# A change to a kernel

A Trainium2 kernel in raw Bass. Each change is traced through the code before it is run; then its result is given, and at the end why.

## The inputs

From the reference program:

~~~python
D_MODEL = 1024
BATCH = 1
SEQ = 1024
DEPTH = 1
MLA_HEADS = 8
QK_NOPE = 64
QK_ROPE = 32
V_HEAD = 64
Q_LORA = 256
KV_LORA = 128
ROPE_THETA = 10000.0
Q_BLOCK = 128
MLA_WIDTH = MLA_HEADS * V_HEAD
RWKV_HEADS = 8
RWKV_HEAD = 64
RWKV_WIDTH = RWKV_HEADS * RWKV_HEAD
DECAY_LORA = 64
A_LORA = 64
GATE_LORA = 128
GN_EPS = 64e-5
N_BRANCHES = 2
MIX_WIDTH = MLA_WIDTH + RWKV_WIDTH
FFN_HIDDEN = 2816
CONV_WIDTH = 3
NORM_EPS = 1e-6
MLA_COLS = Q_LORA + KV_LORA + QK_ROPE
RWKV_COLS = 3 * RWKV_WIDTH + A_LORA + 2 * DECAY_LORA + 2 * GATE_LORA
GATE_COLS = N_BRANCHES * D_MODEL
IN_COLS = MLA_COLS + RWKV_COLS + GATE_COLS
GLA_HEADS = 4
GLA_DK = 64
GLA_DV = 128
GLA_QK_WIDTH = GLA_HEADS * GLA_DK
GLA_WIDTH = GLA_HEADS * GLA_DV
GATE_RANK = 16
GATE_NORMALIZER = 16.0
CHUNK = 64
CONV_WIDTH_2 = D_MODEL // 2
CONV_GROUPS = 8
CONV_K = 3
MIX_WIDTH_2 = GLA_WIDTH + CONV_WIDTH_2
D_FF = int(math.ceil(8 * D_MODEL / 3 / 256) * 256)
COL_Q = GLA_QK_WIDTH
COL_K = GLA_QK_WIDTH
def setup_inputs(seed=0):
    out = dict(first_inputs(seed))
    for name, value in second_inputs(seed + 1).items():
        if name != "x":
            out[name + "_2"] = value
    return out
def setup_inputs(seed=0):
    import zlib
    import numpy as np
    out = dict(_drawn_inputs(seed))
    spreads = {}
    factors = {'q_a_norm_g': 8.0,
     'kv_a_norm_g': 8.0,
     'qn_norm_g': 8.0,
     'qr_norm_g': 8.0,
     'kn_norm_g': 8.0,
     'kr_norm_g': 8.0,
     'w2': 57.617,
     'ln_x_b': 14.53,
     'ffn_conv_b': 4.086,
     'b_gate_2': 8.0,
     'gla_norm_g_2': 24.45,
     'norm2_g_2': 5.06,
     'norm_f_g_2': 8.028,
     'a0': 6.959,
     'k_k': 5.621,
     'k_a': 5.123,
     'ln_x_g': 5.934,
     'norm_ffn_g': 2.739}
    for name, (base, spread) in spreads.items():
        noise = np.random.default_rng([zlib.crc32(name.encode()), seed]).standard_normal(out[name].shape)
        drawn = base * np.exp(spread * noise) if base else spread * noise
        out[name] = __import__('jax').numpy.asarray(drawn.astype(out[name].dtype))
    for name, factor in factors.items():
        out[name] = (out[name] * factor).astype(out[name].dtype)
    return out
~~~

## The kernel

This version passes the check below. Parts that the changes do not touch are left out, as marked.

~~~python
from contextlib import ExitStack
import math
import numpy as np
import concourse.bass as bass
from concourse import mybir
F32 = mybir.dt.float32
I32 = mybir.dt.int32
ACT = mybir.ActivationFunctionType
ALU = mybir.AluOpType
AX = mybir.AxisListType
P = 128
S = 1024
D = 1024
NT = S // P
FF = 2816
NF = FF // P
EPS = 1e-6
GN_EPS = 64e-5
EH = math.exp(-0.5)
SCALE = 1.0 / math.sqrt(96.0)
CONST = ["ident", "SU", "IU", "SL", "IL", "DU", "DL", "OU", "OL", "BD", "TCF", "TCB", "TRI", "REST"]
COLS = [("col", 2), ("invf", 16)]
PCOLS = [("g_mix", 8), ("g_qa", 2), ("g_kva", 1), ("mup", 16), ("mun", 16), ("bg", 16), ("g_ffn", 8),
# ... lines 24 to 45 left out
    def __init__(self, sem):
        self.sem, self.n, self.q, self.seen = sem, 0, [], {}
    def wait(self, *toks):
        for t in toks:
            if t is None:
                continue
            if isinstance(t, list):
                self.wait(*t)
            elif self.seen.get(id(t[0]), 0) < t[1]:
                self.seen[id(t[0])] = t[1]
                self.q.append(lambda e, t=t: e.wait_ge(t[0], t[1]))
    def do(self, fn, *toks):
        self.wait(*toks)
        self.n += 1
        self.q.append(lambda e: fn(e).then_inc(self.sem, 1))
        return (self.sem, self.n)
    def quiet(self, fn, *toks):
        self.wait(*toks)
        self.q.append(lambda e: fn(e))
    def run(self, e):
        for f in self.q:
            f(e)
class Slot:
    def __init__(self, sem, ap=None):
        self.sem, self.n, self.ap, self.free = sem, 0, ap, None
    def dma(self, eng, out, in_, *toks):
        eng.wait(*toks)
        self.n += 16
        eng.q.append(lambda e: e.dma_start(out, in_).then_inc(self.sem, 16))
        return (self.sem, self.n)
def interleave(*gens):
    gens = list(gens)
    while gens:
        for g in list(gens):
            try:
                next(g)
            except StopIteration:
                gens.remove(g)
class K:
    pass
def program(nc, a, out):
    ctx = ExitStack()
    with ctx:
        nsem = [0]
        def sem(name):
            return ctx.enter_context(nc.semaphore(name))
        def sb(name, n):
            return ctx.enter_context(nc.sbuf_tensor(name, [P, n], F32))
        PE, VE, AE, GE, SP = [Eng(sem(f"s_{n}")) for n in ("pe", "ve", "ae", "ge", "sp")]
        def slot(ap=None):
            nsem[0] += 1
            return Slot(sem(f"d{nsem[0]}"), ap)
        X = sb("X", 8192)
        W = sb("W", 4096)
        W1 = sb("W1", 2052)
        NCST = len(CONST) * P + 18
        CS = sb("CS", NCST)
        NPC = sum(n for _, n in PCOLS)
        PC = sb("PC", NPC)
        SM = sb("SM", 1024)
        OTB = sb("OTB", 512)
        def region(st, name, n, dt=F32):
            return st.enter_context(nc.sbuf_tensor(name, [P, n], dt))[:, :]
        FR = mybir.dt.float32r
        room = ExitStack()
        HT, AR, EX = [region(room, n, w) for n, w in (("HT", 8192), ("AR", 22528), ("EX", 4096))]
        ps = ctx.enter_context(nc.psum_tensor("ps", [P, 8, 512], F32))
# ... lines 113 to 120 left out
        def v3(ap, k):
            return ap.rearrange("p (a b) -> p a b", a=k)
        def bc(ap, k):
            return ap.unsqueeze(1).broadcast_to([P, k, ap.shape[1]])
        def bl(ap, k):
            return ap.unsqueeze(2).broadcast_to([P, ap.shape[1], k])
# ... lines 127 to 148 left out
        def release(b, tok, n=1):
            for i in range(n):
                bank_free[b + i] = tok
                bank_held[b + i] = False
        ring = [slot(W[:, i * 1024:(i + 1) * 1024]) for i in range(4)]
        ring_at = [0]
        def load_w(src, n=1024):
            r = ring[ring_at[0] % 4]
            ring_at[0] += 1
            t = r.dma(SP, r.ap[:, 0:n], src, r.free)
            r.free = None
            return r, t
        def mm(o, l, r, start, stop, *toks, mark=False, lax=False):
            f = lambda e: e.matmul(o, l, r, start=start, stop=stop, **({"skip_group_check": True} if lax else {}))
            if mark:
                return PE.do(f, *toks)
            PE.quiet(f, *toks)
        def tr(o, i, *toks, mark=False):
            f = lambda e: e.transpose(o, i, ident)
            if mark:
                return PE.do(f, *toks)
            PE.quiet(f, *toks)
        def act(o, i, f, *toks, **kw):
            return AE.do(lambda e: e.activation(o, i, f, **kw), *toks)
        def tt(o, x, y, op, *toks, eng=None):
            return (eng or VE).do(lambda e: e.tensor_tensor(o, x, y, op), *toks)
        def ts(o, x, s1, s2, o1, o2, *toks, eng=None):
            if s2 is None:
                return (eng or VE).do(lambda e: e.tensor_scalar(o, x, s1, None, o1), *toks)
            return (eng or VE).do(lambda e: e.tensor_scalar(o, x, s1, s2, o1, o2), *toks)
        def stt(o, x, s, y, o1, o2, *toks):
            return VE.do(lambda e: e.scalar_tensor_tensor(out=o, in0=x, scalar=s, in1=y, op0=o1, op1=o2), *toks)
        def red(o, x, *toks, op=ALU.add):
            return VE.do(lambda e: e.tensor_reduce(o, x, AX.X, op), *toks)
        def recip(o, x, *toks):
            return VE.do(lambda e: e.reciprocal(o, x), *toks)
        def cp(eng, o, x, *toks):
            if eng is AE:
                return act(o, x, ACT.Copy, *toks)
            return eng.do(lambda e: e.tensor_copy(o, x), *toks)
        def memset(eng, o, v, *toks):
            return eng.do(lambda e: e.memset(o, v), *toks)
        def last(eng):
            return (eng.sem, eng.n) if eng.n else None
        def all_done():
            return [last(e) for e in (PE, VE, AE, GE)]
        def sm(at, n):
            return SM[:, at:at + n]
        def rstd(o, n, eps, *toks):
            t = ts(o, o, 1.0 / n, eps, ALU.mult, ALU.add, *toks)
            t = act(o, o, ACT.Sqrt, t)
            return recip(o, o, t)
        def transposes(xs, k0, *toks):
            b, fr = acquire()
            for j in range(4):
                tp = tr(ps[:, b, j * P:(j + 1) * P], xs[:, (k0 + j) * P:(k0 + j + 1) * P], fr, *toks, mark=(j == 3))
            return b, tp
        def norm_rows(t, xs, *toks):
            xt = X[:, t * D:(t + 1) * D]
            ss = sm(t, 1)
            tq = act(xs, xt, ACT.Square, *toks, accum_out=ss)
            tq = rstd(ss, D, EPS, tq)
            return ts(xs, xt, ss, None, ALU.mult, None, tq)
# ... lines 212 to 226 left out
        def bg_step():
            if bg[0] is not None and next(bg[0], "end") == "end":
                bg[0] = None
        def need(tok_h, h):
            while isinstance(tok_h, dict) and h not in tok_h:
                assert bg[0] is not None
                bg_step()
            return tok_h[h]
        def start_norm(gain, free):
            ready, tok_h = {}, {}
            tmp = [W1[:, 0:1024], W1[:, 1024:2048]]
            nt = v3(OTB[:, :], 4)
            def run():
                fr = [free, free]
                nt_free = free
                while 0 not in ready:
                    yield
                cur = norm_rows(0, tmp[0], ready[0], free)
                yield
                for t in range(NT):
                    nxt = None
                    if t + 1 in ready:
                        nxt = norm_rows(t + 1, tmp[(t + 1) % 2], ready[t + 1], fr[(t + 1) % 2])
                    for h in range(2):
                        b, tp = transposes(tmp[t % 2], 4 * h, cur)
                        hi, lo = [v3(q, 8)[:, 4 * h:4 * h + 4, t * P:(t + 1) * P] for q in (HH, HL)]
                        te = tt(nt, v3(ps[:, b, :], 4), bl(gain[:, 4 * h:4 * h + 4], P), ALU.mult, tp, nt_free)
                        release(b, te)
                        th = act(hi, nt, ACT.Copy, te, free)
                        nt_free = tt(lo, nt, hi.bitcast(F32), ALU.subtract, th)
                        if t % 4 == 3 and h == 1:
                            tok_h[t // 4] = nt_free
                        if h == 0:
                            yield
                    fr[t % 2] = tp
                    yield
                    if nxt is None and t < NT - 1:
                        while t + 1 not in ready:
                            yield
                        nxt = norm_rows(t + 1, tmp[(t + 1) % 2], ready[t + 1], fr[(t + 1) % 2])
                        yield
                    cur = nxt
            bg[0] = run()
            return ready, tok_h
        HT3 = v3(HT[:, :], 8)
        def feat(src, ncol, tok_h, HT3):
            r, tw = load_w(src)
            w3 = v3(r.ap, 8)
            res = []
            for h in range(2):
                b, fr = acquire()
                for k in range(8):
                    tk = mm(ps[0:ncol, b, :], w3[:, k, 0:ncol], HT3[:, k, h * 512:(h + 1) * 512],
                            k == 0, k == 7, tw, tok_h[h], fr, mark=(k == 7))
                res.append((b, tk))
            r.free = tk
            return res
        xsl = [slot() for _ in range(NT)]
        t_x = [xsl[t].dma(SP, X[:, t * D:(t + 1) * D], a["x"][t * P:(t + 1) * P, :]) for t in range(NT)]
        A = 0
        MC = AR[:, 0:3328]
        CQT = AR[:, 3328:5376]
        CKT = AR[:, 5376:6400]
        WUQ = AR[:, 6400:7936]
        WUKV = AR[:, 7936:8960]
        Q = AR[:, 8960:15104]
        WM = AR[:, 15104:18432]
        tmpn = [AR[:, 18432:19456], AR[:, 19456:20480]]
        s_m = slot()
        t_wm = s_m.dma(SP, v3(WM, 8), a["w_mla"])
        t_wm = s_m.dma(SP, v3(WUQ, 2), a["w_uq"].rearrange("(k p) n -> p k n", p=P))
        t_wm = s_m.dma(SP, WUKV, a["w_ukv"])
        GB = AR[:, 20480:20480 + 192]
        t_wm = s_m.dma(SP, GB[:, 0:64], a["qn_norm_g"].partition_broadcast(P).rearrange("p a n -> p (a n)"))
        t_wm = s_m.dma(SP, GB[:, 64:96], a["qr_norm_g"].partition_broadcast(P).rearrange("p a n -> p (a n)"))
        t_wm = s_m.dma(SP, GB[:, 96:160], a["kn_norm_g"].partition_broadcast(P).rearrange("p a n -> p (a n)"))
        t_wm = s_m.dma(SP, GB[:, 160:192], a["kr_norm_g"].partition_broadcast(P).rearrange("p a n -> p (a n)"))
        POS = AR[:, 20672:20680].bitcast(I32)
        t_wm = s_m.dma(SP, POS, a["pos"])
        AE.wait(t_cst)
        VE.wait(t_cst)
        t_h = norm_first(pc["g_mix"], t_x, tmpn, HT)
        g_d = a["g_d"]
        gst = [slot(W1[:, 512 * i:512 * i + 512]) for i in range(4)]
        def gates_gen():
            i = 0
            for n in range(16):
                r, tw = load_w(a["w_g"][n])
                w3 = v3(r.ap, 8)
                for h in range(2):
                    b, fr = acquire()
                    for k in range(8):
                        tk = mm(ps[:, b, :], w3[:, k, :], HT3[:, k, h * 512:(h + 1) * 512], k == 0, k == 7, tw, t_h[h],
                                fr, mark=(k == 7))
                    r.free = tk
                    st_ = gst[i % 4]
                    te = act(st_.ap, ps[:, b, :], ACT.Sigmoid, tk, st_.free, bias=pc["bg"][:, n:n + 1])
                    release(b, te)
                    st_.free = st_.dma(GE, g_d[n, h], st_.ap, te, st_.free)
                    i += 1
                    yield
        gates = gates_gen()
        def run_gates(n):
            for _ in range(n):
                next(gates, None)
        MC3 = v3(MC, 8)
        WM3 = v3(WM, 8)
        for t in range(NT):
            b, fr = acquire()
            for k in range(8):
                tk = mm(ps[:, b, 0:416], HT3[:, k, t * P:(t + 1) * P], WM3[:, k, :], k == 0, k == 7, t_h[t // 4], t_wm, fr,
                        mark=(k == 7))
            te = cp(AE, MC3[:, t, :], ps[:, b, 0:416], tk)
            release(b, te)
        t_mc = te
        tk_m = tk
        run_gates(4)
        SQ = WM
        SQ3 = v3(SQ, 8)
        tq = tt(SQ, MC, MC, ALU.mult, t_mc, tk_m)
        ss = v3(sm(16, 24), 3)
        tq1 = red(ss[:, 0, :], SQ3[:, :, 0:256], tq)
        tq2 = red(ss[:, 1, :], SQ3[:, :, 256:384], tq)
        tq3 = red(ss[:, 2, :], SQ3[:, :, 384:416], tq)
        ts(ss[:, 0, :], ss[:, 0, :], 1.0 / 256, EPS, ALU.mult, ALU.add, tq1)
        ts(ss[:, 1, :], ss[:, 1, :], 1.0 / 128, EPS, ALU.mult, ALU.add, tq2)
        tq = ts(ss[:, 2, :], ss[:, 2, :], 1.0 / 32, EPS, ALU.mult, ALU.add, tq3)
        tq = act(sm(16, 24), sm(16, 24), ACT.Sqrt, tq)
        tq = recip(sm(16, 24), sm(16, 24), tq)
        tn = None
        for i, (lo, hi) in enumerate(((0, 256), (256, 384), (384, 416))):
            tn = tt(MC3[:, :, lo:hi], MC3[:, :, lo:hi], bl(ss[:, i, :], hi - lo), ALU.mult, tq)
        CQ3 = v3(CQT, 2)
        for t in range(NT):
            b, fr = acquire()
            for j in range(3):
                tk = tr(ps[:, b, j * P:(j + 1) * P], MC3[:, t, j * P:(j + 1) * P], tn, fr, mark=(j == 2))
            te = tt(CQ3[:, :, t * P:(t + 1) * P], v3(ps[:, b, 0:256], 2), bl(pc["g_qa"], P), ALU.mult, tk)
            te = ts(CKT[:, t * P:(t + 1) * P], ps[:, b, 256:384], pc["g_kva"], None, ALU.mult, None)
            release(b, te)
        t_cT = te
        POSF = sm(40, 8)
        ANG, COS, SIN, TMP = [AR[:, 20700 + 128 * i:20828 + 128 * i] for i in range(4)]
        tr0 = cp(VE, POSF, POS, t_wm)
        tr0 = tt(v3(ANG, 8), bl(POSF, 16), bc(cst["invf"], 8), ALU.mult, tr0)
        MAGIC = 12582912.0
        tr0 = ts(TMP, ANG, 1.0 / (2 * math.pi), MAGIC, ALU.mult, ALU.add, tr0)
        tr0 = ts(TMP, TMP, -MAGIC, None, ALU.add, None, tr0)
        C1 = 6.28125
        C2 = float(np.float32(int((2 * math.pi - C1) * 2 ** 20) / 2 ** 20))
        C3 = 2 * math.pi - C1 - C2
        for c in (C1, C2, C3):
            tr0 = stt(ANG, TMP, -c, ANG, ALU.mult, ALU.add, tr0)
        LIM = 3.1415925
        tr0 = ts(ANG, ANG, LIM, -LIM, ALU.min, ALU.max, tr0)
        tr1 = stt(TMP, ANG, -1.0, ANG, ALU.mult, ALU.max, tr0)
        tr1 = ts(TMP, TMP, -1.0, math.pi / 2, ALU.mult, ALU.add, tr1)
        act(SIN, ANG, ACT.Sin, tr0)
        t_rope = act(COS, TMP, ACT.Sin, tr1)
        Q4 = Q.rearrange("p (t h d) -> p t h d", t=8, h=8)
        Q3 = v3(Q, 8)
        KV3 = v3(X[:, :], 8)
        KV4 = X[:, :].rearrange("p (t h d) -> p t h d", t=8, h=8)
        WUQ3 = v3(WUQ, 2)
        for t in range(NT):
            for hh in range(2):
                b, fr = acquire()
                for k in range(2):
                    tk = mm(ps[:, b, 0:384], CQ3[:, k, t * P:(t + 1) * P], WUQ3[:, k, hh * 384:(hh + 1) * 384],
                            k == 0, k == 1, t_cT, fr, mark=(k == 1))
                te = cp(AE, Q3[:, t, hh * 384:(hh + 1) * 384], ps[:, b, 0:384], tk)
                release(b, te)
                b, fr = acquire()
                tk = mm(ps[:, b, :], CKT[:, t * P:(t + 1) * P], WUKV[:, hh * 512:(hh + 1) * 512], True, True, fr,
                        t_cT, mark=True)
                tv = cp(VE, KV3[:, t, hh * 512:(hh + 1) * 512], ps[:, b, :], tk, last(GE))
                release(b, tv)
        t_q, t_kv = te, tv
        s_v = slot()
        for h in range(8):
            t_vd = s_v.dma(GE, a["v_d"][h].rearrange("p (t n) -> p t n", t=8), KV4[:, :, h, 64:128], t_kv)
        run_gates(5)
        SQ = AR[:, 0:4096]
        SQn = SQ.rearrange("p (t h d) -> p t h d", t=8, h=8)
        ssq = [v3(sm(64 + 64 * i, 64), 8) for i in range(3)]
        KR = AR[:, 21300:21556]
        KR3 = v3(KR, 8)
        tkr = tt(KR3, MC3[:, :, 384:416], bc(GB[:, 160:192], 8), ALU.mult, tn, t_wm)
        PE_t = last(PE)
        g3 = lambda ap, o: ap.rearrange("p t h d -> p (t h) d")
        tq = tt(g3(SQn, 0), g3(Q4[:, :, :, 0:64], 0), g3(Q4[:, :, :, 0:64], 0), ALU.mult, t_q, t_kv, tkr, PE_t)
        tq = red(sm(64, 64), g3(SQn, 0), tq)
        SQr = SQ[:, 0:2048].rearrange("p (g d) -> p g d", d=32)
        tq = tt(SQr, g3(Q4[:, :, :, 64:96], 0), g3(Q4[:, :, :, 64:96], 0), ALU.mult, tq)
        tq = red(sm(128, 64), SQr, tq)
        tq = tt(g3(SQn, 0), g3(KV4[:, :, :, 0:64], 0), g3(KV4[:, :, :, 0:64], 0), ALU.mult, tq)
        tq = red(sm(192, 64), g3(SQn, 0), tq)
        ts(sm(64, 64), sm(64, 64), 1.0 / 64, EPS, ALU.mult, ALU.add, tq)
        ts(sm(128, 64), sm(128, 64), 1.0 / 32, EPS, ALU.mult, ALU.add, tq)
        tq = ts(sm(192, 64), sm(192, 64), 1.0 / 64, EPS, ALU.mult, ALU.add, tq)
        tq = act(sm(64, 192), sm(64, 192), ACT.Sqrt, tq)
        run_gates(5)
        tq = recip(sm(64, 192), sm(64, 192), tq)
        qn, qr, kn = g3(Q4[:, :, :, 0:64], 0), g3(Q4[:, :, :, 64:96], 0), g3(KV4[:, :, :, 0:64], 0)
        t1 = tt(qn, qn, bl(sm(64, 64), 64), ALU.mult, tq)
        t2 = tt(qr, qr, bl(sm(128, 64), 32), ALU.mult, tq)
        t3 = tt(kn, kn, bl(sm(192, 64), 64), ALU.mult, tq)
        t1 = tt(qn, qn, bc(GB[:, 0:64], 64), ALU.mult, t1)
        t2 = tt(qr, qr, bc(GB[:, 64:96], 64), ALU.mult, t2)
        t3 = tt(kn, kn, bc(GB[:, 96:160], 64), ALU.mult, t3)
        RA, RB, RC, RD = [AR[:, 1024 * i:1024 * (i + 1)] for i in range(4)]
        def rotate(a4, b4, shp, tok):
            c4, s4 = COS, SIN
            if shp == "q":
                c4 = v3(COS, 8).unsqueeze(2).broadcast_to([P, 8, 8, 16])
                s4 = v3(SIN, 8).unsqueeze(2).broadcast_to([P, 8, 8, 16])
                w = [r.rearrange("p (t h d) -> p t h d", t=8, h=8) for r in (RA, RB, RC, RD)]
            else:
                c4, s4 = v3(COS, 8), v3(SIN, 8)
                w = [v3(r[:, 0:128], 8) for r in (RA, RB, RC, RD)]
            m0 = tt(w[0], a4, c4, ALU.mult, tok, t_rope)
            m1 = tt(w[1], b4, s4, ALU.mult, tok)
            m2 = tt(w[2], b4, c4, ALU.mult, tok)
            m3 = tt(w[3], a4, s4, ALU.mult, tok)
            tt(a4, w[0], w[1], ALU.subtract, m3)
            return tt(b4, w[2], w[3], ALU.add, m3)
        tkr = rotate(KR3[:, :, 0:16], KR3[:, :, 16:32], "k", t3)
        t_qf = rotate(Q4[:, :, :, 64:80], Q4[:, :, :, 80:96], "q", tkr)
        QT = [AR[0:96, 15104 + 1024 * i:16128 + 1024 * i] for i in range(2)]
        KT = [AR[0:96, 17152 + 1024 * i:18176 + 1024 * i] for i in range(2)]
        K96 = [v3(AR[:, 19200 + 768 * i:19968 + 768 * i], 8) for i in range(2)]
        oa_d = a["oa_d"]
        start_att = [t_qf, last(PE)]
        k_free = [None, None]
        t_kr = [cp(VE, K96[i][:, :, 64:96], KR3, start_att) for i in range(2)]
        s_qt = [slot(), slot()]
        q_out = [None, None]
        for h in range(8):
            s_ = h % 2
            K3 = K96[s_]
            tc = [cp(GE, K3[:, :, 0:64], KV4[:, :, h, 0:64], start_att, k_free[s_]), t_kr[s_]]
            toks = []
            for (dst, src) in ((QT[s_], lambda t: Q4[:, t, h, :]), (KT[s_], lambda t: K3[:, t, :])):
                for g in range(2):
                    b, fr = acquire()
                    for j in range(4):
                        tk = tr(ps[0:96, b, j * P:(j + 1) * P], src(4 * g + j), tc, start_att, fr, mark=(j == 3))
                    te = cp(AE if g else VE, dst[:, g * 512:(g + 1) * 512], ps[0:96, b, :], tk, q_out[s_])
                    release(b, te)
                    toks.append(te)
            k_free[s_] = tk
            s_qt[s_].dma(SP, a["qk_d"][h, 0], QT[s_], toks)
            q_out[s_] = s_qt[s_].dma(SP, a["qk_d"][h, 1], KT[s_])
        t_mla = [t_vd] + q_out
        def attention(start):
            QT = [HT[0:96, 2048 * i:2048 * i + 1024] for i in range(2)]
            KT = [HT[0:96, 2048 * i + 1024:2048 * i + 2048] for i in range(2)]
            VH = [v3(HT[:, 4096 + 512 * i:4608 + 512 * i], 8) for i in range(2)]
            PB = [HT[:, 5120 + 1024 * i:6144 + 1024 * i] for i in range(2)]
            OP = HT[:, 7168:8192]
            PT = [W1[:, 1024 * i:1024 * (i + 1)] for i in range(2)]
            s_h = [slot(), slot()]
            h_tok, h_free = {}, [None, None]
            s_oa = slot()
            att = {}
            pb_free, pt_free = [None, None], [None, None]
            fr_o = {"op": None, "ot": None}
            def load(h):
                x = h % 2
                s_h[x].dma(SP, QT[x], a["qk_d"][h, 0], start, h_free[x])
                s_h[x].dma(SP, KT[x], a["qk_d"][h, 1])
                h_tok[h] = s_h[x].dma(SP, VH[x], a["v_d"][h].rearrange("p (t n) -> p t n", t=8))
            def a_scores(i):
                h, q = divmod(i, 8)
                b, fr = acquire(2)
                for j in range(2):
                    tk = mm(ps[:, b + j, :], QT[h % 2][:, q * P:(q + 1) * P], KT[h % 2][:, j * 512:(j + 1) * 512],
                            True, True, h_tok[h], fr, mark=(j == 1))
                m, nb, rs = sm(256 + i % 4, 1), sm(264 + i % 4, 1), sm(272 + i % 4, 1)
                src = ps[:, b:b + 2, :].rearrange("p a b -> p (a b)")
                tm = red(m, src, tk, op=ALU.max)
                tm = ts(nb, m, -SCALE, None, ALU.mult, None, tm)
                te = act(PB[i % 2], src, ACT.Exp, tm, pb_free[i % 2], bias=nb, scale=SCALE, accum_out=rs)
                release(b, te, 2)
                att[i] = te
            def a_transp(i):
                b, fr = acquire(2)
                for j in range(8):
                    tk = tr(ps[:, b + j // 4, (j % 4) * P:(j % 4 + 1) * P], PB[i % 2][:, j * P:(j + 1) * P],
                            att[i], fr, mark=(j in (3, 7)))
                    if j == 3:
                        tk0 = tk
                pb_free[i % 2] = tk
                t0 = cp(AE, PT[i % 2][:, 0:512], ps[:, b, :], tk0, pt_free[i % 2])
                t1 = cp(AE, PT[i % 2][:, 512:1024], ps[:, b + 1, :], tk, pt_free[i % 2])
                release(b, t0)
                release(b + 1, t1)
                att[i] = [att[i], t0, t1]
            def a_pv(i):
                h, q = divmod(i, 8)
                b, fr = acquire()
                for j in range(8):
                    tk = mm(ps[:, b, 0:64], PT[i % 2][:, j * P:(j + 1) * P], VH[h % 2][:, j, :], j == 0, j == 7,
                            att[i], fr, mark=(j == 7))
                pt_free[i % 2] = tk
                if q == 7:
                    h_free[h % 2] = tk
                rs = sm(272 + i % 4, 1)
                tq = recip(rs, rs, att[i])
                dst = v3(OP, 8)[:, q, (h % 2) * 64:(h % 2) * 64 + 64]
                te = ts(dst, ps[:, b, 0:64], rs, None, ALU.mult, None, tq, tk, fr_o["op"])
                release(b, te)
                if i % 16 == 15:
                    pr = h // 2
                    for g in range(2):
                        b, fr = acquire()
                        for j in range(4):
                            tk = tr(ps[:, b, j * P:(j + 1) * P], OP[:, (4 * g + j) * P:(4 * g + j + 1) * P], te, fr,
                                    mark=(j == 3))
                        tw = cp(VE, OTB[:, :], ps[:, b, :], tk, fr_o["ot"])
                        release(b, tw)
                        fr_o["ot"] = s_oa.dma(GE, oa_d[pr * P:(pr + 1) * P, 512 * g:512 * g + 512], OTB[:, :], tw)
                    fr_o["op"] = tk
            load(0)
            yield
            for i in range(64 + 2):
                if i % 8 == 2 and i // 8 + 1 < 8:
                    load(i // 8 + 1)
                if i < 64:
                    a_scores(i)
                    yield
                if 1 <= i <= 64:
                    a_transp(i - 1)
                    yield
                if i >= 2:
                    a_pv(i - 2)
                    yield
            t_att.append(fr_o["ot"])
        t_att = []
        done = all_done() + t_mla
        for e in (PE, VE, AE, GE):
            e.wait(done)
        U = AR[:, 0:12288]
        U3 = v3(U, 8)
        UL = [AR[:, 12288 + 1024 * i:13312 + 1024 * i] for i in range(4)]
        BCT = AR[:, 16384:19456]
        KKB, KAB, RKB, A0B, W0F, W0B = [BCT[:, 512 * i:512 * (i + 1)] for i in range(6)]
        LW = AR[:, 19456:20480]
        A2W, W2B = LW[:, 0:512], LW[:, 512:1024]
        s_b = slot()
        rows = [(KKB, a["k_k"][0:1, :]), (KAB, a["k_a"][0:1, :]), (RKB, a["r_k"][0:1, :]), (A0B, a["a0"][0:1, :]),
                (W0F, a["w0"][0:1, :]), (W0B, a["w0"][1:2, :])]
        for dst, src in rows:
            t_b = s_b.dma(SP, dst, src.partition_broadcast(P).rearrange("p a n -> p (a n)"), done)
        t_b = s_b.dma(SP, A2W[0:64, :], a["a2"])
        t_b = s_b.dma(SP, A2W[64:128, :], a["w2"][0:64, :])
        t_b = s_b.dma(SP, W2B[0:64, :], a["w2"][64:128, :])
        RAW = [X[:, 1100 * i:1100 * i + 1026] for i in range(2)]
        U1 = [X[:, 2200 + 1024 * i:3224 + 1024 * i] for i in range(2)]
        U2 = [X[:, 4300 + 1024 * i:5324 + 1024 * i] for i in range(2)]
        C0 = sm(280, 16)
        tc0 = tt(C0, pc["mup"], pc["mun"], ALU.add)
        tc0 = ts(C0, C0, -1.0, 1.0, ALU.mult, ALU.add, tc0)
        for i in range(2):
            memset(VE, RAW[i][:, 0:1], 0.0)
            tz = memset(VE, RAW[i][:, 1025:1026], 0.0)
        raw_free, u2_free = [None, None], [None, None]
        pend = []
        def fin_shift(ft, n, dst, tok):
            s = ft % 2
            for g in range(2):
                b, fr = acquire()
                for j in range(4):
                    tk = tr(ps[:, b, j * P:(j + 1) * P], U2[s][:, (4 * g + j) * P:(4 * g + j + 1) * P], tok, fr,
                            mark=(j == 3))
                te = cp(AE, U3[:, 4 * g:4 * g + 4, ft * P:(ft + 1) * P], v3(ps[:, b, :], 4), tk)
                release(b, te)
            u2_free[s] = tk
        for ft in range(16):
            n = 64 if ft == 13 else 128
            s = ft % 2
            res = feat(a["w_rw"][ft], n, t_h, HT3)
            for h, (b, tk) in enumerate(res):
                te = cp(AE, RAW[s][0:n, 1 + 512 * h:513 + 512 * h], ps[0:n, b, :], tk, raw_free[s])
                release(b, te)
            t1 = act(U1[s][0:n, :], RAW[s][0:n, 1:1025], ACT.Copy, te, tc0, raw_free[s], scale=C0[0:n, ft:ft + 1])
            t2 = stt(U1[s][0:n, :], RAW[s][0:n, 0:1024], pc["mup"][0:n, ft:ft + 1], U1[s][0:n, :], ALU.mult, ALU.add,
                     t1, tz)
            dst = U2[s] if ft < 12 else UL[ft - 12]
            t3 = stt(dst[0:n, :], RAW[s][0:n, 2:1026], pc["mun"][0:n, ft:ft + 1], U1[s][0:n, :], ALU.mult, ALU.add,
                     t2, u2_free[s] if ft < 12 else None)
            raw_free[s] = t3
            if pend:
                fin_shift(*pend.pop())
            if ft < 12:
                pend.append((ft, n, dst, t3))
            elif ft == 12:
                tl = act(dst[64:128, :], dst[64:128, :], ACT.Tanh, t3)
            elif ft == 13:
                tl = act(dst[0:64, :], dst[0:64, :], ACT.Tanh, t3)
            else:
                tl = act(dst, dst, ACT.Sigmoid, t3)
        t_ul = [tl, t3]
        t_u = te
        t_u = last(AE)
        names = ["r", "k2", "v", "kkn", "b", "sgf", "sgb"]
        rw_d = a["rw_d"]
        RN = sm(300, 64)
        RN3 = v3(RN, 8)
        BS = sm(364, 64)
        BS3 = v3(BS, 8)
        CT = sm(428, 128)
        CT3 = v3(CT, 8)
        KT0, KT1 = X[:, 0:512], X[:, 512:1024]
        VE.wait(t_u, t3, last(PE))
        VE.wait(t_b)
        for t in range(NT):
            tq = tt(KT0, U3[:, t, 512:1024], KKB, ALU.mult, last(VE))
            tq = tt(KT0, KT0, KT0, ALU.mult, tq)
            tq = red(RN3[:, t, :], v3(KT0, 8), tq)
        tq = act(RN, RN, ACT.Sqrt, tq)
        tq = ts(RN, RN, 1e-12, None, ALU.max, None, tq)
        tq = recip(RN, RN, tq)
        t_rn = ts(RN, RN, -1.0, None, ALU.mult, None, tq)
        run_gates(2)
        wb = [[X[:, 1024 + 3584 * i + 512 * j:1536 + 3584 * i + 512 * j] for j in range(7)] for i in range(2)]
# ... lines 653 to 655 left out
        for t in range(NT):
# ... lines 657 to 673 left out
            t1 = stt(bb, kkn, -1.0, aa, ALU.mult, ALU.mult, t1, t_a)
            t2 = stt(tm, aa, -1.0, KAB, ALU.add, ALU.mult, t_a)
            t2 = stt(k2, tm, 1.0, k_, ALU.add, ALU.mult, t2)
            t3 = tt(tm, r_, RKB, ALU.mult, t2)
            t3 = tt(tm, tm, k2, ALU.mult, t3)
            t3 = red(BS3[:, t, :], v3(tm, 8), t3)
            b, fr = acquire()
            for d, (sg, tsg) in enumerate(((sgf, t_f), (sgb, t_g))):
# ... lines 682 to 686 left out
            ss_ = s_st[s]
            for j, (src, tok) in enumerate(((r_, t_u), (k2, t2), (v_, t_u), (kkn, t1), (bb, t1), (sgf, t_f), (sgb, t_g))):
                tw = ss_.dma(GE, rw_d[t, j], src, tok, fre)
            st_free[s] = [tw, t3, tk]
            st_all[t] = tw
            run_gates(2)
        GG = sm(556, 64)
# ... lines 694 to 709 left out
        GS = [UL[2], UL[3]]
        spaces = [[AR[:, 0:14336], EX[:, 0:4096]], [X[:, 0:8192], AR[:, 16384:22528], W[:, 0:4096]]]
        def allocator(regions):
            left = [[r, 0] for r in regions]
            def take(n):
                for x in left:
                    if x[0].shape[1] - x[1] >= n:
                        o = x[0][:, x[1]:x[1] + n]
                        x[1] += n
                        return o
                raise RuntimeError("no room")
            return take
        o_d = a["o_d"]
        o_marks = [{}, {}]
        MU, VR = sm(620, 128), sm(748, 128)
        t_vr = {}
        def stream(d):
            take = allocator(spaces[d])
            M4 = take(2048).rearrange("p (h c n) -> p h c n", h=4, c=4)
            ART = take(1024).rearrange("p (q c n) -> p q c n", q=4, c=2)
            BT, KT = v3(take(1024), 8), v3(take(1024), 8)
            E = [take(512) for _ in range(3)]
# ... lines 732 to 738 left out
            XA, XB = [v3(take(512), 4) for _ in range(2)]
            zv = lambda z: z.rearrange("p h n -> p (h n)").rearrange("p (c h n) -> p c h n", c=2, h=4)
            ZA, ZB = zv(Dn), zv(DT)
            QT_, PT_ = v3(take(256), 2), v3(take(256), 2)
            SS = v3(take(512), 4)
            OB = take(512)
# ... lines 745 to 747 left out
            TC = cst["TCF"] if d == 0 else cst["TCB"]
# ... lines 749 to 753 left out
            o_free = e2_free = None
            b4 = lambda n: bc(cst[n], 4)
            for z in (BT, KT):
                memset(GE, z, 0.0)
            t_zero = last(GE)
            def batch(lhs, rhs, *toks):
                b, fr = acquire()
                for h in range(4):
                    tk = mm(ps[:, b, h * P:(h + 1) * P], lhs[:, h, :], rhs[:, h, :], True, True, fr, *toks,
                            mark=(h == 3))
                return b, v3(ps[:, b, :], 4), tk
            def apply(lhs, z, *toks):
                b, fr = acquire()
                pv = ps[:, b, :].rearrange("p (c h n) -> p c h n", c=2, h=4)
                for h in range(4):
                    tk = mm(pv[:, :, h, :], lhs[:, h, :], z[:, :, h, :], True, True, fr, *toks, mark=(h == 3))
                return b, pv, tk
            def load(i, free):
                t = i if d == 0 else 7 - i
                for dst, jj in ((sg, 5 + d), (r_, 0), (k2, 1), (kkn, 3), (bb, 4)):
                    t1 = s_ld.dma(SP, dst, rw_d[t, jj], free)
                return t1, s_v[i % 2].dma(SP, vb[i % 2], rw_d[t, 2], v_free[i % 2])
            for i in range(8):
# ... lines 777 to 784 left out
                t1 = act(E[1], ps[:, b, :], ACT.Exp, te, scale=EH)
                t2 = act(E[2], E[2], ACT.Exp, te, scale=-EH)
                release(b, t1)
                yield
                for u in range(2):
                    c = slice(256 * u, 256 * u + 256)
                    t_A = tt(Z0[u][:, 0, :, :], v3(kkn[:, c], 4), v3(E[2][:, c], 4), ALU.mult, t2, t_ld)
                t_B = tt(Bt, bb, E[1], ALU.mult, t1, t_ld, eng=GE)
                pt = [t_A, tt(Rt, r_, E[0], ALU.mult, t0, t_ld), t_B,
                      tt(Kt, k2, E[1], ALU.mult, t_B, eng=GE)]
                tT = []
                az = lambda p: Z0[p // 2][:, 0, 2 * (p % 2):2 * (p % 2) + 2, :].rearrange("p h n -> p (h n)")
                for n, (src, dst) in enumerate(((None, ART[:, :, 0, :]), (Rt, ART[:, :, 1, :]), (Bt, BT), (Kt, KT))):
# ... lines 798 to 803 left out
                    else:
                        eng = AE if n == 3 else VE
                        cp(eng, dst[0:64, 0::2, :], v3(ps[0:64, b, :], 4), tk, t_zero)
                        te = cp(eng, dst[64:128, 1::2, :], v3(ps[64:128, b, :], 4))
                    release(b, te)
                    tT.append(te)
# ... lines 810 to 813 left out
                for u in range(2):
                    tM = []
                    for h in range(4):
# ... lines 817 to 821 left out
                        ta = tt(M4[:, h, :, :].rearrange("p (a c) n -> p a (c n)", a=2), v3(ps[:, b, :], 2),
                                bc(mask2, 2), ALU.mult, tk)
                        release(b, ta)
                        tM.append(ta)
# ... lines 826 to 841 left out
                    tDn = tt(Dn, An, b4(dN), ALU.mult, tA)
                    tX = tt(XA, DT, b4("ident"), ALU.add, tDT, tA, eng=GE)
                    b, pv, tk = batch(DT, Dn, tDT, tDn)
                    t2 = cp(AE, D2, pv, tk)
                    release(b, t2)
                    b, pv, tk = batch(Dn, DT, tDT, tDn)
                    t2T = cp(VE, D2T, pv, tk)
                    release(b, t2T)
                    yield
                    b, pv, tk = batch(D2T, D2, t2, t2T)
                    t4 = cp(AE, D4, pv, tk)
                    release(b, t4)
                    b, pv, tk = batch(D2, D2T, t2, t2T)
                    t4T = cp(AE, D4T, pv, tk)
                    release(b, t4T)
# ... lines 857 to 910 left out
                    for q in range(2):
                        p = 2 * u + q
                        tk = mm(ps[:, b, q * P:(q + 1) * P], ZB[:, 0, 2 * q:2 * q + 2, :].rearrange("p h n -> p (h n)"), Bt[:, p * P:(p + 1) * P],
                                True, True, fr, mark=(q == 1))
                    tP = tt(PT_, v3(ps[:, b, 0:256], 2), bc(cst["BD"], 2), ALU.mult, tk)
                    release(b, tP)
                    tP = tt(PT_, PT_, bc(ident, 2), ALU.add, tP, eng=GE)
                    yield
                    b, fr = acquire()
# ... lines 920 to 945 left out
                o3, e3 = v3(OB, 8), v3(E[2], 8)
                t1 = red(mu, o3, tO)
                t1 = ts(mu, mu, 1.0 / 64, None, ALU.mult, None, t1)
                tO = tt(o3, o3, bl(mu, 64), ALU.subtract, t1)
                t1 = tt(e3, o3, o3, ALU.mult, tO, eng=GE)
                e2_free = t_vr[d, t] = red(vr, e3, t1)
                o_marks[d][t] = s_o.dma(GE, o_d[d, t], OB, tO)
                o_free = [o_marks[d][t], t1]
        LG, LB_ = W1[:, 0:512], W1[:, 512:1024]
        G2 = [W1[:, 1024:1536], W1[:, 1536:2048]]
        GT = [slot(HT[:, 4096 + 512 * i:4608 + 512 * i]) for i in range(4)]
        WO = [slot(HT[:, 6144 + 512 * i:6656 + 512 * i]) for i in range(4)]
# ... lines 958 to 969 left out
            def load(n):
                r = WO[n % 4]
                return r, r.dma(SP, r.ap, a["w_o"][n][:, 0:512], r.free)
            def gate(i):
                g = GT[i % 4]
                return g, g.dma(SP, g.ap, g_d[i // 2, i % 2], g.free)
# ... lines 976 to 995 left out
        def attention_and_loads():
            yield from attention(done)
            next(oa_pass)
# ... lines 999 to 1007 left out
        OF = [X[:, 0:4096], X[:, 4096:8192]]
        VV = AR[:, 0:4096]
# ... lines 1010 to 1019 left out
        SQT = AR[:, 6144:10240]
# ... lines 1021 to 1023 left out
        OBT = AR[:, 10240:14336]
        OBT3 = v3(OBT, 4)
        class Mix:
            def __getitem__(self, key):
                p, k, n = key
                o = (AR[:, 16384 + 1024 * k:17408 + 1024 * k] if k < 6 else EX[:, 1024 * (k - 6):1024 * (k - 5)])
                return o[p, n]
        MIX3 = Mix()
        def group_norm():
            tb_free = [None, None]
            for t in range(NT):
                bon = SQT[:, 0:512]
                acc = SQT[:, 512 + 512 * (t % 2):1024 + 512 * (t % 2)]
                tb = tt(v3(bon, 8), v3(VV[:, t * 512:(t + 1) * 512], 8), bl(BS3[:, t, :], 64), ALU.mult, last(VE), t_of[t],
                        eng=GE)
                tb = tt(bon, bon, LB_, ALU.add, tb, eng=GE)
                for d in range(2):
                    b, fr = acquire()
# ... lines 1042 to 1061 left out
        TY = [W1[:, 512 * i:512 * i + 512] for i in range(4)]
        room.close()
        HH, HL, WS = [region(ctx, n, w, FR) for n, w in (("HH", 8192), ("HL", 8192), ("WS", 4096))]
# ... lines 1065 to 1070 left out
            def load(n):
                g = GT[n % 4]
                return g, g.dma(SP, g.ap, g_d[8 + n, h], g.free)
# ... lines 1074 to 1106 left out
        def add_x(t, nh, b, tk):
            xt = X[:, t * D + nh * 512:t * D + nh * 512 + 512]
            te = tt(xt, xt, b, ALU.add, tk, t_xr[t])
            if nh == 1:
                ready[t] = te
            return te
        class Split:
            def __init__(self, WS, free):
                self.WS, self.at, self.free = WS, 0, [free, free]
                self.ahead, self.todo = [], []
            def one(self):
                if not self.todo:
                    return
                src, n = self.todo.pop(0)
                r, tw = load_w(src, n)
                s = self.at % 2
                self.at += 1
                hi, lo = self.WS[:, s * 2048:s * 2048 + n], self.WS[:, s * 2048 + 1024:s * 2048 + 1024 + n]
                t1 = act(hi, r.ap[:, 0:n], ACT.Copy, tw, self.free[s])
                t2 = tt(lo, r.ap[:, 0:n], hi.bitcast(F32), ALU.subtract, t1)
                r.free = t2
                self.ahead.append((s, hi, lo, t2))
            def take(self):
                if not self.ahead:
                    self.one()
                return self.ahead.pop(0)
            def next(self):
                x = self.take()
                self.one()
                return x
# ... lines 1137 to 1180 left out
        def ffn_weights(wg, wu, wd):
            for f0, nf in ((0, 12), (12, 10)):
                for f in range(f0, f0 + nf):
                    sp.todo += [(wg[f], 1024), (wu[f], 1024)]
                sp.todo += [(wd[nh, f0 // 2 + q], 1024) for tg in range(2) for nh in range(2) for q in range(nf // 2)]
# ... lines 1186 to 1194 left out
        def ffn(conv, t_h, then):
            start = [last(PE), last(VE), last(AE), last(GE)]
            room = ExitStack()
            HA = v3(region(room, f"HA{int(conv)}", 12288), 12)
            SA = region(room, f"SA{int(conv)}", 2048, FR)
# ... lines 1200 to 1219 left out
            def featr():
                res = []
                for _ in featr_steps(sp, HH3, HL3, t_h, res):
                    pass
                return res
# ... lines 1225 to 1310 left out
        def then_norm(free):
            ready, tok = start_norm(pc["g_n1"], free)
            t_x1.update(h=tok, ready=ready)
            return ready
# ... lines 1315 to 1317 left out
        AR = region(room, "AR_b", 14336)
        start = [last(PE), last(VE), last(AE), last(GE)]
        QK, V2, OC, ZL = AR[:, 0:4096], AR[:, 4096:8192], AR[:, 8192:12288], AR[:, 12288:14336]
        QK3, V23, OC3, ZL3 = v3(QK, 8), v3(V2, 8), v3(OC, 4), v3(ZL, 8)
        WAG = OC[:, 0:512]
        PA = OC[:, 512:1536]
        ZT = OC[:, 1536:3584]
# ... lines 1325 to 1330 left out
        GP = X[:, 0:4096]
        GP3 = v3(GP, 8)
        xat = [4096]
        def xb(n):
            xat[0] += n
            return X[:, xat[0] - n:xat[0]]
        GN = xb(128)
        x_free, t_gn = [], []
        t_gp = {}
        def ev2(t, nh, b, tk):
# ... lines 1341 to 1350 left out
            te = tt(dst, dst, b, ALU.mult, te)
            t_gp[t, 2] = tt(v3(dst, 4), v3(dst, 4), bc(GN, 4), ALU.mult, te, t_gn, eng=GE)
            return te
        tokmajor3(sp, 8, 3, HH3, HL3, t_h, ev2)
# ... lines 1355 to 1375 left out
        t1 = stt(ZT, ZL, -1.0, ZL, ALU.mult, ALU.max, te)
        t1 = act(ZT, ZT, ACT.Exp, t1, scale=-1.0)
        t1 = act(ZT, ZT, ACT.Ln, t1, bias=1.0)
        t_la = stt(ZL, ZL, 0.0, ZT, ALU.min, ALU.subtract, t1)
        UC, CC = W1[:, 0:1026], W1[:, 1026:2050]
# ... lines 1381 to 1406 left out
        QKT, ST, SG, TS = [xb(512) for _ in range(4)]
        GD = sm(876, 32)
        RS2 = sm(908, 32)
        def gla():
            t_sg = memset(VE, SG, 0.0, x_free)
# ... lines 1412 to 1414 left out
            for t in range(NT):
# ... lines 1416 to 1420 left out
                t1 = act(Enb, ps[:, b, 0:256], ACT.Exp, scale=-1.0 / 16)
                t2 = act(Er, ps[:, b, 256:512], ACT.Exp, scale=1.0 / 16)
                release(b, t2)
                b, fr = acquire()
                for q in range(2):
# ... lines 1426 to 1432 left out
                m1 = tt(ki, kk, Enb, ALU.mult, t1)
                m2 = stt(ks0, kk, cst["col"][:, 0:1], Er, ALU.mult, ALU.mult, t2, s_free)
                m3 = stt(ks1, kk, cst["col"][:, 1:2], Er, ALU.mult, ALU.mult, t2)
                e_free = m3
                yield
# ... lines 1438 to 1453 left out
                for h in range(2):
                    t_st = tt(ST3[:, h::2, :], v3(ps[:, (b0, b1)[h], 0:256], 2), bc(cst["TRI"], 2), ALU.mult, tk,
                              st_free)
                    release((b0, b1)[h], t_st)
# ... lines 1458 to 1486 left out
                release(bo, te)
                t1 = act(ST, og, ACT.Square, te, t_mst)
                rs = RS2[:, 4 * t:4 * t + 4]
                t1 = red(rs, ST3, t1)
                st_free = t1
                t1 = rstd(rs, 128, EPS, t1)
# ... lines 1493 to 1514 left out
        def add2(t, nh, b, tk):
            xt = X[:, t * D + nh * 512:t * D + nh * 512 + 512]
            te = tt(xt, xt, b, ALU.add, tk, t_xr[t])
            if nh == 1:
                ready[t] = te
            return te
# ... lines 1521 to 1523 left out
        def then_out(free):
            NFB = W1[:, 1024:2048]
# ... lines 1526 to 1528 left out
            def run():
                for t in range(NT):
                    while t not in ready:
                        yield
                    xt = X[:, t * D:(t + 1) * D]
                    ss = sm(940 + t, 1)
                    tq = act(W1[:, 0:1024], xt, ACT.Square, ready[t], free,
                             last(AE), accum_out=ss)
                    tq = rstd(ss, D, EPS, tq)
# ... lines 1538 to 1551 left out
        def _(e):
            PE.run(e)
        @block.vector
        def _(e):
            VE.run(e)
        @block.scalar
        def _(e):
            AE.run(e)
        @block.gpsimd
        def _(e):
            GE.run(e)
        @block.sync
        def _(e):
            SP.run(e)
def kernel(**inputs):
# ... lines 1567 to 1570 left out
    def feat(w, n=P):
        return asc(w.reshape(8, P, -1, n).transpose(2, 1, 0, 3).reshape(-1, P, 8 * n))
    def tok(w):
        k, n = w.shape
        return asc(w.reshape(k // 256, 2, P, n // 512, 512).transpose(3, 0, 2, 1, 4).reshape(n // 512, k // 256, P, 1024))
    def cols(v):
        return v.reshape(-1, P).T
# ... lines 1578 to 1608 left out
    for n, v in ins.items():
        v = asc(v)
        arrays[f"in_{n}"] = v
        a[n] = nc.dram_tensor(f"in_{n}", v.shape, mybir.dt.from_np(v.dtype), kind="ExternalInput").ap()
    a["oa_d"] = nc.dram_tensor("oa_d", [512, 1024], F32, kind="Internal").ap()
    a["qk_d"] = nc.dram_tensor("qk_d", [8, 2, 96, 1024], F32, kind="Internal").ap()
    a["v_d"] = nc.dram_tensor("v_d", [8, P, 512], F32, kind="Internal").ap()
    a["x_d"] = nc.dram_tensor("x_d", [8, P, 1024], F32, kind="Internal").ap()
    a["g_d"] = nc.dram_tensor("g_d", [16, 2, P, 512], F32, kind="Internal").ap()
    a["rw_d"] = nc.dram_tensor("rw_d", [8, 7, P, 512], F32, kind="Internal").ap()
    a["o_d"] = nc.dram_tensor("o_d", [2, 8, P, 512], F32, kind="Internal").ap()
    out = nc.dram_tensor("out_0", [1024, 1024], F32, kind="ExternalOutput").ap()
# ... lines 1621 to 1624 left out
~~~

## The check

Each version is built for the chip and then run in the instruction-level simulator with its race detector on. The run must end, and the outputs must be finite and agree with the reference within bounds. A version can fail by a data race, a semaphore race, a deadlock, NaN or inf, wrong values, a read of memory that it has not written, or a refusal by the build. The simulator fills memory that was never written with NaN and refuses most reads of bytes that still belong to an earlier tile.

## Change 1, to the kernel above

~~~diff
--- before.py
+++ after.py
@@ -414,13 +414,14 @@
         tkr = tt(KR3, MC3[:, :, 384:416], bc(GB[:, 160:192], 8), ALU.mult, tn, t_wm)
         PE_t = last(PE)
         g3 = lambda ap, o: ap.rearrange("p t h d -> p (t h) d")
-        tq = tt(g3(SQn, 0), g3(Q4[:, :, :, 0:64], 0), g3(Q4[:, :, :, 0:64], 0), ALU.mult, t_q, t_kv, tkr, PE_t)
-        tq = red(sm(64, 64), g3(SQn, 0), tq)
-        SQr = SQ[:, 0:2048].rearrange("p (g d) -> p g d", d=32)
-        tq = tt(SQr, g3(Q4[:, :, :, 64:96], 0), g3(Q4[:, :, :, 64:96], 0), ALU.mult, tq)
-        tq = red(sm(128, 64), SQr, tq)
-        tq = tt(g3(SQn, 0), g3(KV4[:, :, :, 0:64], 0), g3(KV4[:, :, :, 0:64], 0), ALU.mult, tq)
-        tq = red(sm(192, 64), g3(SQn, 0), tq)
+        SQk = AR[:, 15104:19200].rearrange("p (g d) -> p g d", d=64)
+        SQr = EX[:, 0:2048].rearrange("p (g d) -> p g d", d=32)
+        t1 = act(g3(SQn, 0), g3(Q4[:, :, :, 0:64], 0), ACT.Square, t_q, t_kv, tkr, PE_t)
+        t2 = act(SQr, g3(Q4[:, :, :, 64:96], 0), ACT.Square)
+        t3 = act(SQk, g3(KV4[:, :, :, 0:64], 0), ACT.Square)
+        red(sm(64, 64), g3(SQn, 0), t1)
+        red(sm(128, 64), SQr, t2)
+        tq = red(sm(192, 64), SQk, t3)
         ts(sm(64, 64), sm(64, 64), 1.0 / 64, EPS, ALU.mult, ALU.add, tq)
         ts(sm(128, 64), sm(128, 64), 1.0 / 32, EPS, ALU.mult, ALU.add, tq)
         tq = ts(sm(192, 64), sm(192, 64), 1.0 / 64, EPS, ALU.mult, ALU.add, tq)
@@ -433,7 +434,6 @@
         t3 = tt(kn, kn, bl(sm(192, 64), 64), ALU.mult, tq)
         t1 = tt(qn, qn, bc(GB[:, 0:64], 64), ALU.mult, t1)
         t2 = tt(qr, qr, bc(GB[:, 64:96], 64), ALU.mult, t2)
-        t3 = tt(kn, kn, bc(GB[:, 96:160], 64), ALU.mult, t3)
         RA, RB, RC, RD = [AR[:, 1024 * i:1024 * (i + 1)] for i in range(4)]
         def rotate(a4, b4, shp, tok):
             c4, s4 = COS, SIN
@@ -454,7 +454,7 @@
         t_qf = rotate(Q4[:, :, :, 64:80], Q4[:, :, :, 80:96], "q", tkr)
         QT = [AR[0:96, 15104 + 1024 * i:16128 + 1024 * i] for i in range(2)]
         KT = [AR[0:96, 17152 + 1024 * i:18176 + 1024 * i] for i in range(2)]
-        K96 = [v3(AR[:, 19200 + 768 * i:19968 + 768 * i], 8) for i in range(2)]
+        K96 = [v3(EX[:, 2048 + 768 * i:2816 + 768 * i], 8) for i in range(2)]
         oa_d = a["oa_d"]
         start_att = [t_qf, last(PE)]
         k_free = [None, None]
@@ -464,7 +464,8 @@
         for h in range(8):
             s_ = h % 2
             K3 = K96[s_]
-            tc = [cp(GE, K3[:, :, 0:64], KV4[:, :, h, 0:64], start_att, k_free[s_]), t_kr[s_]]
+            tc = [tt(K3[:, :, 0:64], KV4[:, :, h, 0:64], bc(GB[:, 96:160], 8), ALU.mult, start_att, k_free[s_], eng=GE),
+                  t_kr[s_]]
             toks = []
             for (dst, src) in ((QT[s_], lambda t: Q4[:, t, h, :]), (KT[s_], lambda t: K3[:, t, :])):
                 for g in range(2):
~~~

### Trace

1. Diff, in order.
 - Hunk 1: three squares move from VE `tt` to AE `act(..., ACT.Square)`. The outputs are SQn in AR 0:4096, SQr in EX 0:2048 and SQk in AR 15104:19200. Three VE reductions follow into SM 64:128, 128:192 and 192:256.
 - Hunk 2: the multiplication of kn by GB[:, 96:160] goes. `t3` is now the token of the rstd multiplication.
 - Hunk 3: K96 moves from AR 19200:20736 to EX 2048:3584.
 - Hunk 4: the GE copy of K becomes a GE multiplication by GB[:, 96:160].

2. Shapes of the squares.
 - Q4 has t stride 768 and h stride 96, and 8*96 = 768, so `(t h)` merges to 64 groups.
 - KV4 has strides 1024 and 128, and 8*128 = 1024, so it merges too.
 - SQn is 64 x 64 = 4096, SQr is 64 x 32 = 2048, and SQk has 19200-15104 = 4096 = 64 x 64. Inputs and outputs are [P,64,64], [P,64,32] and [P,64,64].
 - Each reduction over X gives 64 values for a 64-wide SM slice. ScalarE reads and writes SBUF, and a free size of 4096 is within its limit. The shapes agree.

3. Does the first Square overwrite live bytes? AR 0:4096 covers MC (0:3328) and the start of CQT (3328:4096).
 - The last VE reader of MC is `tkr = tt(KR3, MC3[:, :, 384:416], ...)`, and AE waits for tkr.
 - PE reads MC in the transposes and CQT in the q matmuls. Both precede `PE_t = last(PE)`, which AE also waits for.
 - Its source Q was written by AE itself, and the explicit wait on `t_q` covers this read after write. KV4 was written by VE and is covered by `t_kv`.

4. The second and third `act` carry no tokens. Is that a hole? The waits of the first stand ahead of them in the same AE queue, so they issue only after t_q, t_kv, tkr and PE_t. None reads what another of the three writes: the outputs are AR 0:4096, EX 0:2048 and AR 15104:19200, against inputs Q at AR 8960:15104 and X. Q ends exactly at 15104, so SQk does not touch it.

5. What lived in AR 15104:19200?
 - WM (15104:18432) was read by PE for the 416-column matmuls and then reused as the older SQ. That SQ was read by tq1 to tq3 on VE, all with counts below t_kv.
 - The first tmpn holds 18432:19456. The body of `norm_first` is left out. Its results t_h feed PE matmuls before PE_t, and the passed operands are `tmpn` and HT, so any reader that produced HT is ordered before.
 - The DMA into WM was met by `t_wm` before its first PE read.

6. The reductions. `red(sm(64,64), ..., t1)`, `red(..., t2)` and `tq = red(..., t3)` wait on AE counts n, n+1, n+2.
 - Do the `ts` on SM 64:128 and 128:192 read a result with no wait? The first `ts` waits for `tq`, the third reduction's VE count; a count that high needs both earlier VE increments too. The second `ts` sits behind that wait.
 - The Sqrt over sm(64,192) waits for the third `ts`, whose count includes the other two. This is closed by the counter.

7. The VE waits removed were t_q, t_kv, tkr and PE_t. Which VE writes relied on them?
 - The RA to RD writes at AR 0:4096 land on CQT and SQn. VE has waited for AE's t1, which came after PE_t, so the order is transitive.
 - The in-place writes to Q and kn must follow AE's square reads. They wait for `recip`, which waits for AE's Sqrt, whose count lies above all three squares.

8. Does the lower `t3` leave a hole in `rotate`? The VE order is: qn rstd (count n), qr rstd (n+1), kn rstd = t3 (n+2), qn gain (n+3), qr gain (n+4).
 - rotate "k" waits only for n+2. It reads KR3, written long before, and COS and SIN through t_rope; it writes RA to RD columns 0:128. It does not touch qr, so the unfinished gains do no harm.
 - It issues six operations, n+5 to n+10. rotate "q" waits for tkr = n+10, which cannot be reached before n+4 has incremented. The qr gain is therefore complete when Q4[..., 64:96] is read, and the scratch from the "k" call is free.
 - `t_qf` is n+16 and covers the qn gain for the transposes. Within `rotate`, `m3` guards the products. This suspicion does not hold.

9. K96 in EX. EX is 4096 wide. Slot 0 is 2048:2816, slot 1 is 2816:3584, each 8 x 96. SQr ends at 2048, so they are disjoint.
 - Columns 64:96 of each row are written by `t_kr` and 0:64 by the GE `tt`. The transposes wait for `tc`, which holds both, so no byte is read unwritten.
 - Printed uses of EX otherwise begin in `spaces` and `Mix`, after `e.wait(done)`. SP meets `done` at its first s_b DMA.

10. GB must now survive into the head loop. GB is AR 20480:20672. The old K96[1], 19968:20736, would have overwritten columns 96:160, but it has moved away.
 - ANG begins at 20700, KR at 21300, KT ends at 19200, and RA to RD end at 4096. Nothing printed writes GB before the loop ends.
 - The later `LW = AR[:, 19456:20480]` stops below GB, and its DMA follows `done` anyway.

11. The GE `tt`. Operands: K3[:, :, 0:64] [P,8,64], KV4[:, :, h, 0:64] [P,8,64], bc(GB[:, 96:160], 8) [P,8,64]. All are SBUF, which GpSimd may use.
 - Is the GB DMA visible to GE? GE waits for t_qf on VE, and VE met t_wm before tkr, at the copy of POS into POSF.
 - Head 0: k_free is None, slot 0. Head 1: slot 1. Head 2: slot 0 waits for head 0's last K transpose, which PE completes after the earlier ones. Head 7: slot 1 waits for head 5's. No GE instruction reads another's output, so the Trainium skill's GPSIMD warning about Q7 cores not ordering each other has no object here.
 - The shared VE/GE port only delays.

12. QT and KT overlay SQk. The copies wait for tk, whose transposes waited for start_att with t_qf, after the last reduction. The AE copies inherit the same order.

13. Values: k is kn * rstd * kn_norm_g, with the same factors in the same order. After the rstd multiplication, KV4 columns 0:64 have no other printed reader, and V in 64:128 is unscaled. Square of fp32 with fp32 sums differs at most in rounding; the Trainium skill's ScalarE page puts square in the 1-ULP budget.

14. Deadlock: AE's new waits point at earlier-recorded PE and VE instructions. Those depend only on things recorded before them, including the gates' Sigmoids already in AE's queue. No cycle forms.

15. Weighing: no fault was found. The riskiest new access is the GE read of GB inside the head loop, closed by the K96 move to EX; next is the lower t3, closed by tkr's higher VE count. The unseen part of `norm_first` leaves a small residue. The forecast is a pass.

Verdict before the run: it passes the check (chance of passing: 93 in 100).

### Result

The version passed the check.

## Why change 1 passed

A near version failed with a data race:

~~~text
RaceCondition: Single-core race (core 0)
WRITE(AR) without proper synchronization with prior op READ(AR) which is Pool instruction #28, but this WRITE is only synchronized with Pool instructions through #4.
Prior Instruction I-25674 :  PL TensorTensor wait:S[s_pe]>=78 out=[dt.float32@AR_set+19200:[[22528, 128], [96, 8], [1, 64]]] in=[dt.float32@X_set:[[8192, 128], [1024, 8], [1, 64]], dt.float32@AR_set+20576:[[22528, 128], [0, 8], [1, 64]]] op=AluOpType.mult  update:S[s_ge]++1
Current Instruction I-17018 : DVE TensorCopy out=[dt.float32@AR_set+20032:[[22528, 128], [96, 8], [1, 32]]] in=[dt.float32@AR_set+21300:[[22528, 128], [1, 256]]]  update:S[s_ve]++1
~~~

From that version to this one:

~~~diff
--- before.py
+++ after.py
@@ -455,5 +455,5 @@
         QT = [AR[0:96, 15104 + 1024 * i:16128 + 1024 * i] for i in range(2)]
         KT = [AR[0:96, 17152 + 1024 * i:18176 + 1024 * i] for i in range(2)]
-        K96 = [v3(AR[:, 19200 + 768 * i:19968 + 768 * i], 8) for i in range(2)]
+        K96 = [v3(EX[:, 2048 + 768 * i:2816 + 768 * i], 8) for i in range(2)]
         oa_d = a["oa_d"]
         start_att = [t_qf, last(PE)]
~~~

The easiest place to break is the GB read that now sits in the head loop: `tt(K3[:, :, 0:64], KV4[:, :, h, 0:64], bc(GB[:, 96:160], 8), ALU.mult, ..., eng=GE)`. GB[:, 96:160] is AR 20576:20640. The line that keeps it intact is `K96 = [v3(EX[:, 2048 + 768 * i:2816 + 768 * i], 8) for i in range(2)]`.

The near version differs only there and keeps K96[1] at AR 19968:20736. Its `t_kr` copy starts at 20032 with row step 96 and width 32, so its seventh row covers 20608:20640, inside the gain. The message names this pair: Pool I-25674 reads AR+20576 and writes AR+19200 (slot 0, likely head 0), while DVE I-17018 writes AR+20032. Both follow `start_att`, but nothing makes the VE copy wait for the Pool read. The copy is ordered only through Pool #4, and the read is #28.

The slot 1 multiplication would itself write 20544:20608, so ordering alone would not have kept the gain (not run).

In the kernel before the change, VE made the last read of these columns ahead of `t_qf`, and `t_kr` waits for that token.

The rule, from the message and the code: a write needs a wait covering earlier reads of its bytes on another engine.

On a chip. No chip run of this version is shown, and a pass in the simulator leaves that open.

The trace in hindsight. The forecast was right. Step 10 decided it: GB must survive into the head loop, and the old K96[1] at 19968:20736 would have overwritten columns 96:160. Recounting its rows confirms this: 20544:20608 from columns 0:64 and 20608:20640 from columns 64:96. The VE counts in step 8 also recount: the first `rotate` ends at n+10, the second at n+16. The pass settles, for the simulator, the overlay of SQk on WM and `tmpn`, the lower `t3`, and the use of EX before `room.close()`. Step 5 rested partly on the left-out body of `norm_first`, and steps 9, 10 and 13 speak only of printed uses.

To carry over. When a multiplication by a constant moves to a later loop on another engine, list every buffer written from the old read to the new last read and compare its column range, row by row, with the constant's. A buffer that could safely reuse the dead constant before may now overwrite it.
